# A change to a kernel

A Trainium2 kernel in Tile. Each change is traced through the code before it is run; then its result is given, and at the end why.

## The inputs

From the reference program:

~~~python
D_MODEL = 1024
BATCH = 1
SEQ = 512
DEPTH = 1
D_MIX = D_MODEL
D_RNN = D_MIX // 2
RNN_BLOCKS = 8
RNN_BW = D_RNN // RNN_BLOCKS
CONV_W = 4
RG_C = 8.0
D_ATT = D_MIX - D_RNN
HEAD_DIM = 64
N_HEADS = D_ATT // HEAD_DIM
Q_BLOCK = 128
D_FF = 2816
N_IN = 2 * D_RNN + 3 * D_ATT
EPS = 1e-6
kernel_name = "hybrid_rglru_stickbreaking_macaron"
_drawn_inputs = setup_inputs
def setup_inputs(seed: int = 0) -> dict:
    key = jax.random.key(seed)
    ks = jax.random.split(key, 24)
    f32 = jnp.float32
    def nrm(k, shape, scale):
        return jax.random.normal(k, shape, f32) * scale
    def gain(k, n):
        return 1.0 + 0.02 * jax.random.normal(k, (DEPTH, n), f32)
    a_base = jax.random.uniform(ks[13], (DEPTH, D_RNN), f32, 0.9, 0.999)
    s = a_base ** (1.0 / RG_C)
    rg_lambda = jnp.log(s) - jnp.log1p(-s)
    return {
        "x": nrm(ks[0], (BATCH, SEQ, D_MODEL), 1.0),
        "ffn1_norm": gain(ks[1], D_MODEL),
        "ffn1_w_gate": nrm(ks[2], (DEPTH, D_MODEL, D_FF), D_MODEL ** -0.5),
        "ffn1_w_up": nrm(ks[3], (DEPTH, D_MODEL, D_FF), D_MODEL ** -0.5),
        "ffn1_w_down": nrm(ks[4], (DEPTH, D_FF, D_MODEL), D_FF ** -0.5),
        "mix_norm": gain(ks[5], D_MODEL),
        "w_in": nrm(ks[6], (DEPTH, D_MODEL, N_IN), D_MODEL ** -0.5),
        "conv_w": nrm(ks[7], (DEPTH, CONV_W, D_RNN), CONV_W ** -0.5),
        "conv_b": nrm(ks[8], (DEPTH, D_RNN), 0.01),
        "rg_w_a": nrm(ks[9], (DEPTH, RNN_BLOCKS, RNN_BW, RNN_BW), RNN_BW ** -0.5),
        "rg_b_a": nrm(ks[10], (DEPTH, D_RNN), 0.01),
        "rg_w_x": nrm(ks[11], (DEPTH, RNN_BLOCKS, RNN_BW, RNN_BW), RNN_BW ** -0.5),
        "rg_b_x": nrm(ks[12], (DEPTH, D_RNN), 0.01),
        "rg_lambda": rg_lambda,
        "q_norm": gain(ks[14], HEAD_DIM),
        "k_norm": gain(ks[15], HEAD_DIM),
        "rnn_out_norm": gain(ks[16], D_RNN),
        "attn_out_norm": gain(ks[17], D_ATT),
        "w_out": nrm(ks[18], (DEPTH, D_MIX, D_MODEL), D_MIX ** -0.5),
        "ffn2_norm": gain(ks[19], D_MODEL),
        "ffn2_w_gate": nrm(ks[20], (DEPTH, D_MODEL, D_FF), D_MODEL ** -0.5),
        "ffn2_w_up": nrm(ks[21], (DEPTH, D_MODEL, D_FF), D_MODEL ** -0.5),
        "ffn2_w_down": nrm(ks[22], (DEPTH, D_FF, D_MODEL), D_FF ** -0.5),
    }
def setup_inputs(seed=0):
    import zlib
    import numpy as np
    out = dict(_drawn_inputs(seed))
    spreads = {}
    factors = {'ffn1_norm': 5.355,
     'mix_norm': 2.892,
     'rg_b_a': 64.0,
     'rg_b_x': 64.0,
     'q_norm': 8.0,
     'k_norm': 8.0,
     'rnn_out_norm': 133.124,
     'attn_out_norm': 137.052,
     'ffn2_norm': 30.559,
     'conv_b': 6.765}
    for name, (base, spread) in spreads.items():
        noise = np.random.default_rng([zlib.crc32(name.encode()), seed]).standard_normal(out[name].shape)
        drawn = base * np.exp(spread * noise) if base else spread * noise
        out[name] = __import__('jax').numpy.asarray(drawn.astype(out[name].dtype))
    for name, factor in factors.items():
        out[name] = (out[name] * factor).astype(out[name].dtype)
    return out
~~~

## The kernel

This version passes the check below.

~~~python
from contextlib import ExitStack, nullcontext
import concourse.bass as bass
import concourse.tile as tile
from concourse import mybir
from concourse.masks import make_identity
from concourse._compat import with_exitstack
F32 = mybir.dt.float32
F32R = mybir.dt.float32r
BF16 = mybir.dt.bfloat16
AF = mybir.ActivationFunctionType
ALU = mybir.AluOpType
PSUM = bass.MemoryType.PSUM
P = 128
T = 512
D = 1024
KD = D // P
DFF = 2816
NF = DFF // P
DR = 512
NJ = DR // P
NB = T // P
HD = 64
NH = 8
EPS = 1e-6
RG_C = 8.0
PLAIN = 6
CHUNKS = [6, 6, 6, 4]
TH = T // 2
WARM = 9
STEPS = "ZFZFZWZFWZWFZWZPWZFWZWZPWZFWZWPWFCWFPCCSCR"
C_G1, C_GM, C_G2 = 0, 8, 16
C_CW, C_CB, C_BA, C_BX, C_LAM = 24, 40, 44, 48, 52
C_RN, C_AN, C_QN, C_KN = 56, 60, 64, 65
NVEC = 66
@with_exitstack
def hybrid_layer_kernel(
    ctx: ExitStack,
    tc: tile.TileContext,
    xT: bass.AP,
    vecs: bass.AP,
    wg1: bass.AP,
    wu1: bass.AP,
    wd1: bass.AP,
    w_rg: bass.AP,
    w_qkv: bass.AP,
    w_gate: bass.AP,
    w_out: bass.AP,
    wg2: bass.AP,
    wu2: bass.AP,
    wd2: bass.AP,
    out: bass.AP,
):
    nc = tc.nc
    const = ctx.enter_context(tc.tile_pool(name="const", bufs=1))
    wpool = ctx.enter_context(tc.tile_pool(name="wpool", bufs=3))
    xpool = ctx.enter_context(tc.tile_pool(name="xpool", bufs=1))
    stat = ctx.enter_context(tc.tile_pool(name="stat", bufs=2))
    banks = {}
    def psum(name, **tags):
        if banks:
            banks.pop("stack").close()
        banks["stack"] = ExitStack()
        banks["pool"] = banks["stack"].enter_context(
            tc.tile_pool(name=f"ps_{name}", bufs=1, space=PSUM, reuse_waits="tile")
        )
        banks["tags"] = tags
    def f32(ap):
        return ap.bitcast(F32)
    def bank(name, tag="b"):
        return banks["pool"].tile([P, T], F32, tag=tag, name=name, bufs=banks["tags"][tag])
    mhalf = const.tile([P, 8], F32, tag="mhalf", name="mhalf")
    nc.vector.memset(mhalf, -0.5)
    vec = const.tile([P, NVEC], F32, tag="vec", name="vec")
    nc.scalar.dma_start(vec, vecs)
    warm = const.tile([P, 8], F32, tag="warm", name="warm")
    nc.scalar.activation(warm, mhalf, AF.Sigmoid)
    ones = const.tile([P, P], F32, tag="ones", name="ones")
    nc.vector.memset(ones, 1.0)
    ident = const.tile([P, P], F32, tag="ident", name="ident")
    make_identity(nc, ident)
    fut = const.tile([P, P], F32, tag="fut", name="fut")
    nc.vector.memset(fut, 0.0)
    nc.gpsimd.affine_select(
        out=fut, in_=fut, pattern=[[-1, P]], compare_op=ALU.is_gt, fill=-1e30, base=0, channel_multiplier=1
    )
    halves_b = []
    for src, n in ((ident, "ident_b"), (fut, "fut_b")):
        t = const.tile([P, 2, P], BF16, tag=n, name=n)
        for half in range(2):
            for to in range(2):
                nc.vector.tensor_copy(t[to * HD : (to + 1) * HD, half, :], src[half * HD : (half + 1) * HD, :])
        halves_b.append(t)
    ident_b, fut_b = halves_b
    x = [xpool.tile([P, T], F32, tag=f"x{k}", name=f"x{k}") for k in range(KD)]
    def weights(src, name, n=KD * P, rows=1):
        raw = wpool.tile([P, n], F32, tag="wr", name=f"r_{name}")
        nc.sync.dma_start(raw if rows == 1 else raw.rearrange("p (k m) -> p k m", k=rows), src)
        return parts(raw, name, n)
    def parts(raw, name, n):
        hi = wpool.tile([P, n], F32R, tag="wh", name=f"h_{name}", bufs=4)
        nc.scalar.copy(hi, raw)
        lo = wpool.tile([P, n], F32R, tag="wl", name=f"l_{name}", bufs=4)
        nc.vector.tensor_sub(lo, raw, f32(hi))
        return hi, lo
    def weights_early(*args):
        with tc.high_priority(offset=200):
            return weights(*args)
    def mm3(out_, wh, wl, ah, al, start, stop):
        nc.tensor.matmul(out_, wh, ah, start=start, stop=False)
        nc.tensor.matmul(out_, wh, al, start=False, stop=False)
        return nc.tensor.matmul(out_, wl, ah, start=False, stop=stop)
    class Normed:
        def __init__(self, name):
            self.name = name
            self.h, self.l = {}, {}
            self.acc = None
        def add(self, xk, gain, j):
            n = self.name
            h = xpool.tile([P, T], F32R, tag="xh", name=f"xh_{n}{j}", bufs=8)
            high = nc.scalar.activation(h, xk, AF.Copy, scale=gain)
            l = xpool.tile([P, T], F32R, tag="xl", name=f"xl_{n}{j}", bufs=8)
            nc.vector.scalar_tensor_tensor(
                l, xk, gain, f32(h), op0=ALU.mult, op1=ALU.subtract
            )
            self.h[j], self.l[j] = h, l
            return high
        def square(self, xk, j, engine=None):
            n = self.name
            if self.acc is None:
                self.acc = stat.tile([P, T], F32, tag="sqa", name=f"sqa_{n}", bufs=1)
                nc.scalar.activation(self.acc, xk, AF.Square)
            else:
                sq = stat.tile([P, T], F32, tag="sq", name=f"sq_{n}{j}")
                nc.scalar.activation(sq, xk, AF.Square)
                (engine or nc.gpsimd).tensor_add(self.acc, self.acc, sq)
        def rsqrt(self, dim, tag="y"):
            n = self.name
            pt = self.pt = bank(f"pst_{n}", tag)
            for b in range(NB):
                self.summed = nc.tensor.matmul(
                    pt[:, b : b + 1],
                    self.acc[:, b * P : (b + 1) * P],
                    ones[:, 0:1],
                    start=True,
                    stop=True,
                )
            m = stat.tile([P, NB], F32, tag="m", name=f"m_{n}")
            nc.vector.tensor_scalar(
                m, pt[:, 0:NB], 1.0 / dim, EPS, op0=ALU.mult, op1=ALU.add
            )
            r = stat.tile([P, NB], F32, tag="r", name=f"r_{n}")
            nc.gpsimd.tensor_tensor(r, m, mhalf[:, 0:NB], op=ALU.pow)
            self.r = r
        def spread(self, same=False):
            n, r = self.name, self.r
            pt = self.pt if same else bank(f"psr_{n}", "y")
            for b in range(NB):
                self.spreading = nc.tensor.transpose(
                    pt[:, b * P : (b + 1) * P], r[:, b : b + 1].to_broadcast([P, P]), ident
                )
            rb = stat.tile([P, T], F32, tag="rb", name=f"rb_{n}", bufs=1)
            nc.scalar.copy(rb, pt)
            self.rb = rb
    B11, B21, B22, T1, T2, T3, T4 = range(7)
    def ffn(name, xn, wg, wu, wd, first, done):
        def products(f, between=None, tag="b"):
            n = f"{name}{f}"
            c = f % 2 * KD * P
            gh, gl = weights(wg[f // 2][:, c : c + KD * P], f"g{n}")
            uh, ul = weights(wu[f // 2][:, c : c + KD * P], f"u{n}")
            pg, pu = (bank(f"{p}{n}", tag) for p in ("pg", "pu"))
            each = ((pg, gh, gl), (pu, uh, ul))
            order = [(e, k) for e in each for k in range(KD)]
            if f == 0:
                order = [(e, k) for k in range(KD) for e in each]
            for i, ((pt, wh, wl), k) in enumerate(order):
                s = slice(k * P, (k + 1) * P)
                mm3(pt, wh[:, s], wl[:, s], xn.h[k], xn.l[k], k == 0, k == KD - 1)
                if between and i == KD - 1:
                    between()
            return pg, pu
        if first:
            ahead = first()
            ahead.append(products(len(ahead), tag="y"))
        else:
            ahead = [products(0), products(1)]
            xn.rsqrt(D)
            ahead.append(products(len(ahead), xn.spread, "y"))
        rb = xn.rb
        with tc.tile_pool(name=f"ffn_{name}", bufs=1, reuse_waits="tile") as fp:
            def flat(ap):
                return ap.rearrange("p c t -> p (c t)")
            def pair_tiles(p):
                n = f"{name}{p}"
                g = fp.tile([P, 4, TH], F32, tag="g", name=f"gg{n}", bufs=2)
                u = fp.tile([P, 4, TH], F32, tag="u", name=f"uu{n}")
                return g, u
            def split(u, p, i):
                n = f"{name}{p}"
                h = fp.tile([P, 2, T], F32R, tag=f"hh{i}", name=f"hh{n}")
                l = fp.tile([P, 2, T], F32R, tag=f"hl{i}", name=f"hl{n}")
                for t in range(2):
                    src = flat(u[:, 2 * t : 2 * t + 2, :])
                    nc.scalar.copy(h[:, t, :], src)
                    nc.vector.tensor_sub(l[:, t, :], src, f32(h[:, t, :]))
                return [(h[:, t, :], l[:, t, :]) for t in range(2)]
            def plain(p, i):
                g, u = pair_tiles(p)
                for t in range(2):
                    f = 2 * p + t
                    if f == len(ahead):
                        ahead.append(products(f))
                    gg, uu = flat(g[:, 2 * t : 2 * t + 2, :]), flat(u[:, 2 * t : 2 * t + 2, :])
                    pg, pu = ahead[f]
                    nc.vector.tensor_mul(gg, pg, rb)
                    nc.scalar.activation(gg, gg, AF.Silu)
                    nc.vector.tensor_mul(uu, pu, rb)
                    last = nc.vector.tensor_mul(uu, uu, gg)
                    if f < PLAIN - 2:
                        plain.last = last
                return split(u, p, i)
            held = {}
            def operands():
                extra = [6]
                def tiles(n):
                    if extra[0]:
                        extra[0] -= 1
                        i = extra[0]
                        return [fp.tile([P, 2, TH], F32R, tag=f"x{c}{i}", name=f"x{c}_{n}") for c in "hl"]
                    return [
                        xpool.tile([P, 2, TH], F32R, tag=f"x{c}", name=f"x{c}_{n}", bufs=8) for c in "hl"
                    ]
                for k in range(KD // 2):
                    n = f"s{name}{k}"
                    b = fp.tile([P, 8, TH], F32, tag="b", name=f"b{n}")
                    for kk, o in ((2 * k, b[:, 0:2, :][:, ::-1, :]), (2 * k + 1, b[:, 2:4, :])):
                        h, l = (f32(p[kk]).rearrange("p (c t) -> p c t", c=2) for p in (xn.h, xn.l))
                        nc.vector.tensor_add(o, h, l)
                        nc.vector.tensor_mul(o, o, rb.rearrange("p (c t) -> p c t", c=2))
                    nc.vector.tensor_sub(
                        b[:, 4:8:2, :], b[:, 1:4:2, :], b[:, 0:1, :].to_broadcast([P, 2, TH])
                    )
                    for o, t, m in ((5, 4, 3), (7, 5, 2)):
                        nc.vector.scalar_tensor_tensor(
                            b[:, o, :], b[:, t, :], -1.0, b[:, m, :], op0=ALU.mult, op1=ALU.subtract
                        )
                    for s in (B11, B22, T2, T4):
                        if s == T4 and k % 2:
                            h, l, o = *operands.last, 1
                        else:
                            h, l = tiles(f"{n}_{s}")
                            o = 0
                        w = 1 if s == T4 else 2
                        if w == 1:
                            operands.last = h, l
                        src = b[:, s + 1 : s + 1 + w, :]
                        nc.scalar.copy(h[:, o : o + w, :], src)
                        nc.vector.tensor_sub(l[:, o : o + w, :], src, f32(h[:, o : o + w, :]))
                        for i in range(w):
                            held[k, s + i] = h[:, o + i, :], l[:, o + i, :]
            def matrix(w, c, p):
                n = f"{c}{name}{p}"
                q = 4 * P
                raw = fp.tile([P, 4, q], F32, tag="raw", name=f"r{n}", bufs=3)
                nc.sync.dma_start(raw, w[p].rearrange("p (s w) -> p s w", s=4))
                sums = fp.tile([P, 3, q], F32, tag="sums", name=f"s{n}", bufs=2)
                with tc.issue_after(plain.last.ins):
                    nc.vector.tensor_add(sums[:, 1, :], raw[:, 2, :], raw[:, 0, :])
                s1 = raw[:, 0, :]
                nc.vector.tensor_add(s1, s1, raw[:, 1, :])
                nc.vector.tensor_add(sums[:, 0, :], raw[:, 2, :], s1)
                nc.vector.tensor_add(sums[:, 2, :], raw[:, 3, :], sums[:, 0, :])
                groups = [
                    [raw[:, 2:4, :]],
                    [sums[:, 0:1, :], raw[:, 0:1, :]],
                    [sums[:, 1:3, :]],
                    [raw[:, 1:2, :]],
                ]
                ws = []
                def get(group):
                    if group < len(ws):
                        return ws[group]
                    width = sum(a.shape[1] for a in groups[group]) * q
                    hi = wpool.tile([P, width], F32R, tag="wh", name=f"h_{n}{group}", bufs=4)
                    lo = wpool.tile([P, width], F32R, tag="wl", name=f"l_{n}{group}", bufs=4)
                    o = 0
                    for a in groups[group]:
                        a = flat(a)
                        to = slice(o, o + a.shape[1])
                        nc.scalar.copy(hi[:, to], a)
                        nc.vector.tensor_sub(lo[:, to], a, f32(hi[:, to]))
                        o += a.shape[1]
                    ws.append((hi, lo))
                    return hi, lo
                px, py = (bank(f"p{i}{n}", "b")[:, :TH] for i in "xy")
                def product(pt, group, half, b, start):
                    wh, wl = get(group)
                    for k in range(KD // 2):
                        s = slice((half * 4 + k) * P, (half * 4 + k + 1) * P)
                        bh, bl = held[k, b]
                        for i, (l, r) in enumerate(((wh, bh), (wh, bl), (wl, bh))):
                            nc.tensor.matmul(
                                pt, l[:, s], r, start=start and k == 0 and i == 0,
                                stop=k == KD // 2 - 1 and i == 2, skip_group_check=True,
                            )
                return [
                    (px, 0, 0, B11, True), (py, 0, 1, B21, True),
                    (px, 1, 0, T2, False), (py, 1, 1, T1, True),
                    (px, 2, 0, T3, False), (py, 2, 1, B22, False),
                    (px, 3, 0, T4, False),
                ], product
            def fast(p, i):
                g, u = pair_tiles(p)
                def keep(o, c):
                    def after(pt):
                        nc.scalar.copy(o[:, c, :], pt)
                    return after
                def add(o, c):
                    def after(pt):
                        nc.vector.tensor_add(o[:, c, :], pt, o[:, c, :])
                    return after
                def last_gate(pt):
                    nc.scalar.activation(g[:, 2, :], pt, AF.Silu, scale=-1.0)
                both = {}
                for c, w, o, end in (("g", wg, g, last_gate), ("u", wu, u, keep(u, 2))):
                    after = [keep(o, 0), add(o, 0), keep(o, 1), keep(o, 3), add(o, 3), add(o, 1), end]
                    steps, product = matrix(w, c, p)
                    both[c] = [(product, *z) for z in zip(steps, after)]
                for c in "g0 g1 u0 u1 g2 g3 u2 u3 g4 g5 u4 g6 u5 u6".split():
                    product, step, after = both[c[0]][int(c[1])]
                    product(*step)
                    after(step[0])
                    if c == "g5":
                        nc.scalar.activation(flat(g[:, 0:2, :]), flat(g[:, 0:2, :]), AF.Silu)
                        nc.scalar.activation(g[:, 3, :], g[:, 3, :], AF.Silu, scale=-1.0)
                nc.vector.tensor_mul(u[:, 0:2, :], u[:, 0:2, :], g[:, 0:2, :])
                nc.vector.scalar_tensor_tensor(
                    u[:, 2:4, :], u[:, 2:4, :], -1.0, g[:, 2:4, :], op0=ALU.mult, op1=ALU.mult
                )
                return split(u, p, i)
            f0 = 0
            for nf in CHUNKS:
                hs = []
                for i in range(nf // 2):
                    p = f0 // 2 + i
                    hs += (plain if 2 * p < PLAIN else fast)(p, i)
                last = f0 + nf == NF
                for k in range(KD):
                    n = f"{name}{f0}_{k}"
                    per = 2 if last else 1
                    if k % per == 0:
                        src = wd[k : k + per, :, f0 * P : (f0 + nf) * P].rearrange("k p m -> p k m")
                        two = weights(src, f"d{n}", per * nf * P, per)
                    wh, wl = (w[:, k % per * nf * P : (k % per + 1) * nf * P] for w in two)
                    cuts = (0, 3 * P, T) if last and done is None and k == KD - 1 else (0, T)
                    for t0, t1 in zip(cuts, cuts[1:]):
                        t = slice(t0, t1)
                        pt = bank(f"pd{n}_{t0}", "y")
                        for i in range(nf):
                            s = slice(i * P, (i + 1) * P)
                            mm3(pt[:, t], wh[:, s], wl[:, s], hs[i][0][:, t], hs[i][1][:, t], i == 0, i == nf - 1)
                        nc.vector.scalar_tensor_tensor(
                            x[k][:, t], pt[:, t], 0.5, x[k][:, t], op0=ALU.mult, op1=ALU.add
                        )
                        if last and done is None:
                            nc.sync.dma_start(out[:, k, t], x[k][:, t])
                    if last and done is not None:
                        done(k)
                if f0 == 0:
                    operands()
                f0 += nf
    psum("ffn_a", b=4, y=4)
    pt = bank("warm")
    for _ in range(WARM):
        nc.tensor.matmul(pt[:, :P], ones, ones, start=True, stop=True)
    n1 = Normed("a")
    def first_products():
        with tc.tile_pool(name="first", bufs=1, reuse_waits="tile") as fi:
            ws = [(w, f) for f in range(3) for w in (wg1, wu1)]
            raw, hi, lo, pts = [], [], [], []
            last = None
            for i in range(len(ws)):
                raw.append(fi.tile([P, KD * P], F32, tag=f"wr{i}", name=f"first_r{i}"))
                hi.append(fi.tile([P, KD * P], F32R, tag=f"wh{i}", name=f"first_h{i}"))
                lo.append(fi.tile([P, KD * P], F32R, tag=f"wl{i}", name=f"first_l{i}"))
                pts.append(bank(f"first_p{i}", "by"[i // 4]))
            for kk in range(KD // 2):
                s = slice(2 * kk * P, (2 * kk + 2) * P)
                nc.sync.dma_start(x[2 * kk], xT[:, 2 * kk, :])
                for i, (w, f) in enumerate(ws):
                    nc.sync.dma_start(raw[i][:, s], w[f // 2][:, f % 2 * KD * P :][:, s])
                nc.sync.dma_start(x[2 * kk + 1], xT[:, 2 * kk + 1, :])
            for kk in range(KD // 2):
                s = slice(2 * kk * P, (2 * kk + 2) * P)
                ks = (2 * kk, 2 * kk + 1)
                for k in ks:
                    n1.add(x[k], vec[:, C_G1 + k : C_G1 + k + 1], k)
                    if k == ks[0]:
                        for i in range(len(ws)):
                            if i == 0 or kk == 0 and i % 2 == 0:
                                nc.vector.tensor_copy(hi[i][:, s], raw[i][:, s])
                            else:
                                copied = nc.scalar.copy(hi[i][:, s], raw[i][:, s])
                                last = copied if kk == 1 else last
                        for i in range(len(ws)):
                            nc.vector.tensor_sub(lo[i][:, s], raw[i][:, s], f32(hi[i][:, s]))
                if kk == KD // 2 - 2:
                    with tc.issue_after(last.ins):
                        for k in range(KD):
                            n1.square(x[k], k, nc.vector)
                for k in ks:
                    s = slice(k * P, (k + 1) * P)
                    if k == KD - 1:
                        n1.rsqrt(D)
                    for wp, xp in ((hi, n1.h), (hi, n1.l), (lo, n1.h)):
                        if k == KD - 1 and wp is lo:
                            n1.spread()
                        for i in range(len(ws)):
                            nc.tensor.matmul(
                                pts[i],
                                wp[i][:, s],
                                xp[k],
                                start=k == 0 and wp is hi and xp is n1.h,
                                stop=k == KD - 1 and wp is lo,
                            )
        return [(pts[i], pts[i + 1]) for i in range(0, len(ws), 2)]
    nm = Normed("m")
    def into(norm, c, squares=True):
        def done(k):
            done.last = norm.add(x[k], vec[:, c + k : c + k + 1], k)
            if squares:
                norm.square(x[k], k)
        return done
    ffn("a", n1, wg1, wu1, wd1, first_products, into(nm, C_GM))
    psum("mix", b=6, y=2)
    mix = ctx.enter_context(ExitStack())
    mp = mix.enter_context(tc.tile_pool(name="mix", bufs=2, reuse_waits="tile"))
    lam = vec[:, C_LAM : C_LAM + NJ]
    sm = [mp.tile([P, NJ], F32, tag=f"lam{i}", name=f"lam{i}", bufs=1) for i in range(5)]
    nc.scalar.activation(sm[0], lam, AF.Abs)
    nc.scalar.activation(sm[0], sm[0], AF.Sigmoid, scale=-1.0)
    nc.vector.tensor_scalar(sm[1], sm[0], -1.0, 2.0, op0=ALU.mult, op1=ALU.add)
    nc.vector.reciprocal(sm[1], sm[1])
    nc.vector.tensor_mul(sm[1], sm[1], sm[0])
    nc.vector.tensor_mul(sm[2], sm[1], sm[1])
    nc.vector.tensor_scalar(sm[3], sm[2], 1.0 / 17, 1.0 / 15, op0=ALU.mult, op1=ALU.add)
    for d in (13, 11, 9, 7, 5, 3, 1):
        nc.vector.tensor_mul(sm[3], sm[3], sm[2])
        nc.vector.tensor_scalar_add(sm[3], sm[3], 1.0 / d)
    nc.vector.tensor_mul(sm[3], sm[3], sm[1])
    nc.vector.tensor_scalar(sm[4], lam, -1.0, 0.0, op0=ALU.mult, op1=ALU.max)
    nc.vector.scalar_tensor_tensor(sm[4], sm[3], 2.0, sm[4], op0=ALU.mult, op1=ALU.add)
    half_c = mp.tile([P, NJ], F32, tag="half_c", name="half_c", bufs=1)
    nc.vector.tensor_scalar_mul(half_c, sm[4], RG_C / 2)
    neg_c = mp.tile([P, NJ], F32, tag="neg_c", name="neg_c", bufs=1)
    nc.vector.tensor_scalar_mul(neg_c, sm[4], -RG_C)
    gq = mp.tile([P, 1], F32, tag="gq", name="gq", bufs=1)
    nc.vector.tensor_scalar_mul(gq, vec[:, C_QN : C_QN + 1], HD**-0.5)
    gk = vec[:, C_KN : C_KN + 1]
    def weights_gate():
        raw = wpool.tile([P, NJ * P], F32, tag="wr", name="gate_r")
        nc.sync.dma_start(raw, w_gate)
        hi = rp.tile([P, NJ * P], F32R, tag="gate_h", name="gate_h", bufs=1)
        nc.scalar.copy(hi, raw)
        lo = rp.tile([P, NJ * P], F32R, tag="gate_l", name="gate_l", bufs=1)
        nc.vector.tensor_sub(lo, raw, f32(hi))
        return hi, lo
    def v1(c):
        return vec[:, c : c + 1]
    rnn = ExitStack()
    rp = rnn.enter_context(tc.tile_pool(name="rnn", bufs=1, reuse_waits="tile"))
    tau = rp.tile([P, NJ, T], F32, tag="tau", name="tau")
    dec = rp.tile([P, NJ, T], F32, tag="dec", name="dec")
    ix, gel, conv, box = [], [], [], {}
    def project(j, between=None):
        ws = [weights_early(w_rg[c], f"{n}{j}") for c, n in ((j, "xr"), (NJ + j, "ga"))]
        pts = [bank(f"p{n}{j}", "y" if (j, n) == (0, "ga") else "b") for n in ("xr", "ga")]
        order = [(i, k) for i in range(2) for k in range(KD)]
        if j == 0:
            order = [(i, k) for k in range(KD) for i in range(2)]
        for i, k in order:
            s = slice(k * P, (k + 1) * P)
            (wh, wl), ks = ws[i], [kk for ii, kk in order if ii == i]
            mm3(pts[i], wh[:, s], wl[:, s], nm.h[k], nm.l[k], k == ks[0], k == ks[-1])
            if between and (i, k) == order[KD - 1]:
                between()
        return pts
    def convolve(j, pr, pg):
        xr = rp.tile([P, T + 3], F32, tag="xr", name=f"xr{j}")
        nc.vector.memset(xr[:, 0:3], 0.0)
        nc.vector.tensor_mul(xr[:, 3:], pr, nm.rb)
        g = rp.tile([P, T], F32, tag=f"gel{j}", name=f"gel{j}")
        nc.vector.tensor_mul(g, pg, nm.rb)
        xc = rp.tile([P, T], F32, tag="xc", name=f"xc{j}", bufs=2)
        nc.gpsimd.tensor_scalar(
            xc, xr[:, 3:], v1(C_CW + 3 * NJ + j), v1(C_CB + j), op0=ALU.mult, op1=ALU.add
        )
        for w in range(3):
            nc.vector.scalar_tensor_tensor(
                xc, xr[:, w : w + T], v1(C_CW + w * NJ + j), xc, op0=ALU.mult, op1=ALU.add
            )
        xch = rp.tile([P, T], F32R, tag="xch", name=f"xch{j}", bufs=2)
        nc.scalar.copy(xch, xc)
        xcl = rp.tile([P, T], F32R, tag="xcl", name=f"xcl{j}", bufs=2)
        nc.vector.tensor_sub(xcl, xc, f32(xch))
        conv.append((xc, xch, xcl))
        g2 = rp.tile([P, T], F32, tag="g2", name=f"g2{j}")
        nc.scalar.activation(g2, g, AF.Square)
        k0 = 2.0 * (2.0 / 3.141592653589793) ** 0.5
        engine = nc.vector if j == NJ - 1 else nc.gpsimd
        engine.tensor_scalar(g2, g2, k0 * 0.044715, k0, op0=ALU.mult, op1=ALU.add)
        engine.tensor_mul(g2, g2, g)
        box["gelu"] = nc.scalar.activation(g2, g2, AF.Sigmoid)
        nc.gpsimd.tensor_mul(g, g, g2)
        gel.append(g)
    def gate(j, after=None):
        xc, xch, xcl = conv[j]
        s = slice(j * P, (j + 1) * P)
        pts = [bank(f"pa{j}_{half}", "y") for half in range(2)]
        halves = [slice(half * HD, (half + 1) * HD) for half in range(2)]
        with tc.issue_after(after.ins) if after else nullcontext():
            for n, (w, y) in enumerate(((gate_h, xch), (gate_h, xcl), (gate_l, xch))):
                for pt, rows in zip(pts, halves):
                    box["gated"] = nc.tensor.matmul(pt, w[rows, s], y[rows, :], start=n == 0, stop=n == 2)
        i = rp.tile([P, T], F32, tag=f"ix{j}", name=f"ix{j}")
        for pt, own, other in zip(pts, halves, halves[::-1]):
            nc.scalar.activation(dec[own, j, :], pt[own, :], AF.Sigmoid, bias=vec[own, C_BA + j : C_BA + j + 1])
            box["gate"] = nc.scalar.activation(
                i[own, :], pt[other, :], AF.Sigmoid, bias=vec[other, C_BX + j : C_BX + j + 1]
            )
        with tc.issue_after(box["gelu"].ins):
            box["tanh"] = nc.scalar.activation(tau[:, j, :], dec[:, j, :], AF.Tanh, scale=half_c[:, j : j + 1])
        nc.gpsimd.tensor_mul(i, i, xc)
        ix.append(i)
    yrh, yrl = [], []
    yn = Normed("r")
    def recur():
        with tc.issue_after(box["tanh"].ins):
            for j in range(NJ):
                last = nc.scalar.activation(dec[:, j, :], dec[:, j, :], AF.Exp, scale=neg_c[:, j : j + 1])
        with tc.issue_after(last.ins):
            for j in range(NJ):
                last = nc.scalar.activation(tau[:, j, :], tau[:, j, :], AF.Sqrt)
        with tc.issue_after(last.ins):
            nc.scalar.activation(warm, mhalf, AF.Sigmoid)
        for j in range(NJ):
            nc.vector.tensor_mul(ix[j], ix[j], tau[:, j, :])
            nc.vector.scalar_tensor_tensor(
                ix[j], dec[:, j, :], 1.0, ix[j], op0=ALU.add, op1=ALU.mult
            )
            nc.vector.tensor_tensor_scan(
                tau[:, j, :], dec[:, j, :], ix[j], 0.0, op0=ALU.mult, op1=ALU.add
            )
            nc.vector.tensor_mul(gel[j], gel[j], tau[:, j, :])
            yn.square(gel[j], j, nc.vector)
    def rnn_out():
        yn.spread(same=True)
        for j in range(NJ):
            nc.vector.tensor_mul(gel[j], gel[j], yn.rb)
            h = xpool.tile([P, T], F32R, tag="xh", name=f"yrh{j}", bufs=8)
            nc.scalar.activation(h, gel[j], AF.Copy, scale=v1(C_RN + j))
            l = xpool.tile([P, T], F32R, tag="xl", name=f"yrl{j}", bufs=8)
            nc.vector.scalar_tensor_tensor(
                l, gel[j], v1(C_RN + j), f32(h), op0=ALU.mult, op1=ALU.subtract
            )
            yrh.append(h)
            yrl.append(l)
    def weights_out(k, c, n):
        src = w_out[k : k + n, :, c * DR : (c + 1) * DR].rearrange("k p m -> p k m")
        wh, wl = weights_early(src, f"o{c}_{k}", n * DR, n)
        return [[p[:, i * DR : (i + 1) * DR] for p in (wh, wl)] for i in range(n)]
    qkT = {}
    for n in "qk":
        for p in "hl":
            qkT[n + p] = mp.tile([P, NJ, T], F32R, tag=f"{n}T{p}", name=f"{n}T{p}", bufs=1)
    v = []
    def project_qkv(c, n, between):
        pts = [bank(f"p{n}{b}", "y" if n == "v" and b > 1 else "b") for b in range(NB)]
        done, after = 0, None
        for kk in range(KD // 2):
            wh, wl = (weights if n == "v" and kk == 0 else weights_early)(w_qkv[c, kk], f"{n}{kk}")
            ks = (2 * kk, 2 * kk + 1)
            order = [(k, b) for k in ks for b in range(NB)]
            if kk == KD // 2 - 1 or n == "v" and kk == 0:
                order = [(k, b) for b in range(NB) for k in ks]
            for k, b in order:
                t = slice(b * P, (b + 1) * P)
                s = slice((k % 2) * DR, (k % 2 + 1) * DR)
                with tc.issue_after(after.ins) if after else nullcontext():
                    last = mm3(pts[b], nm.h[k][:, t], nm.l[k][:, t], wh[:, s], wl[:, s], k == 0, k == KD - 1)
                done += 1
                if done in between:
                    after = between[done](last) or after
        return pts
    def heads(ap):
        return ap.rearrange("p (h d) -> p h d", h=NH)
    def norm_heads(n, pts):
        nats = []
        for b in range(NB):
            rb = nm.r[:, b : b + 1]
            sq = rp.tile([P, DR], F32, tag="nsq", name=f"nsq{n}{b}", bufs=1)
            nc.scalar.activation(sq, pts[b], AF.Square, scale=rb)
            m = stat.tile([P, NH], F32, tag="m8", name=f"m8{n}{b}")
            nc.vector.tensor_reduce(m, heads(sq), axis=mybir.AxisListType.X, op=ALU.add)
            nc.vector.tensor_scalar(m, m, 1.0 / HD, EPS, op0=ALU.mult, op1=ALU.add)
            r = stat.tile([P, NH], F32, tag="r8", name=f"r8{n}{b}")
            nc.gpsimd.tensor_tensor(r, m, mhalf, op=ALU.pow)
            tag, bufs = ("nat", 3) if n == "q" else (("xch", "xcl")[b % 2], 2)
            nat = rp.tile([P, DR], F32, tag=tag, name=f"nat{n}{b}", bufs=bufs)
            nc.vector.scalar_tensor_tensor(
                heads(nat),
                heads(pts[b]),
                rb,
                r.unsqueeze(2).to_broadcast([P, NH, HD]),
                op0=ALU.mult,
                op1=ALU.mult,
            )
            nats.append(nat)
        return nats
    def turn(n, nats, blocks=range(NB), after=None):
        for b in blocks:
            nat = nats[b]
            pt = bank(f"pt{n}{b}")
            with tc.issue_after(after.ins) if after else nullcontext():
                for j in range(NJ):
                    s = slice(j * P, (j + 1) * P)
                    last = nc.tensor.transpose(pt[:, s], nat[:, s], ident)
            gain = gq if n == "q" else gk
            dh = qkT[n + "h"][:, :, b * P : (b + 1) * P]
            dl = qkT[n + "l"][:, :, b * P : (b + 1) * P]
            src = pt.rearrange("p (j t) -> p j t", j=NJ)
            nc.scalar.activation(dh, src, AF.Copy, scale=gain)
            nc.vector.scalar_tensor_tensor(
                dl, src, gain, f32(dh), op0=ALU.mult, op1=ALU.subtract
            )
        return last
    pj = [project(0)]
    nm.rsqrt(D)
    pj.append(project(1, nm.spread))
    gate_h, gate_l = weights_gate()
    convolve(0, *pj[0])
    convolve(1, *pj[1])
    pq = project_qkv(0, "q", {16: lambda last: gate(0), 28: lambda last: gate(1)})
    nq = norm_heads("q", pq)
    pj.append(project(2))
    convolve(2, *pj[2])
    turn("q", nq)
    pj.append(project(3, lambda: gate(2)))
    convolve(3, *pj[3])
    def gate_and_recur(last):
        gate(3, last)
        recur()
        return box["gated"]
    pk = project_qkv(1, "k", {3: gate_and_recur})
    first_out = weights_out(0, 0, 2)
    nk = norm_heads("k", pk)
    pv = project_qkv(
        2,
        "v",
        {
            10: lambda last: yn.rsqrt(DR, "b"),
            14: lambda last: rnn_out(),
            19: lambda last: turn("k", nk, (0, 1), last),
            21: lambda last: turn("k", nk, (2,), last),
            24: lambda last: turn("k", nk, (3,), last),
        },
    )
    for b in range(NB):
        rb = nm.r[:, b : b + 1]
        v.append(mp.tile([P, DR], F32, tag=f"v{b}", name=f"v{b}", bufs=1))
        nc.scalar.activation(v[b], pv[b], AF.Copy, scale=rb)
    rnn.close()
    psum("att", z=4, w=2, o=1, y=1)
    def weigh_out(pt, ws, yh, yl, js):
        wh, wl = ws
        for j in js:
            s = slice(j * P, (j + 1) * P)
            last = mm3(pt, wh[:, s], wl[:, s], yh[j], yl[j], j == 0, j == NJ - 1)
        return last
    W = 3 * P
    with tc.tile_pool(name="att", bufs=2, reuse_waits="tile") as ap:
        yah, yal = [], []
        na = Normed("t")
        marks = {}
        for qbs in ((3,), (2,), (1, 0)):
            w = sum(qb + 1 for qb in qbs) * P
            m = ap.tile([P, 2 * w], F32, tag=f"m{qbs[0]}", name=f"marks{qbs[0]}", bufs=1)
            nc.gpsimd.memset(m, 0.0)
            for head in range(2):
                c = head * w
                for qb in qbs:
                    c += (qb + 1) * P
                    if c < 2 * w:
                        nc.gpsimd.memset(m[:, c - 1 : c], 1.0)
            marks[qbs] = m
        last = []
        def step():
            return tc.issue_after(last[-1].ins) if last else nullcontext()
        def weigh(qbs, pair):
            pzs = [bank(f"pz{qbs[0]}_{h}", "z") for h in pair]
            col = 0
            for qb in qbs:
                n = (qb + 1) * P
                nn = max(n, 256)
                for a, b in (("qh", "kh"), ("qh", "kl"), ("ql", "kh")):
                    with step():
                        for i, h in enumerate(pair):
                            rows = slice(i * HD, (i + 1) * HD)
                            both = nc.tensor.matmul(
                                pzs[i][:, col : col + nn],
                                qkT[a][rows, h // 2, qb * P : (qb + 1) * P],
                                qkT[b][rows, h // 2, :nn],
                                start=a + b == "qhkh",
                                stop=False,
                            )
                    last.append(both)
                for half in range(2):
                    with step():
                        for i in range(2):
                            rows = slice(i * HD, (i + 1) * HD)
                            both = nc.tensor.matmul(
                                pzs[i][:, col + n - P : col + n],
                                ident_b[rows, half, :],
                                fut_b[rows, half, :],
                                start=False,
                                stop=half == 1,
                            )
                    last.append(both)
                col += n
            u = f"{qbs[0]}_{pair[0]}"
            s = ap.tile([P, 2, col], F32, tag="s", name=f"s{u}")
            be = ap.tile([P, 2, col], F32, tag="be", name=f"be{u}", bufs=3)
            rest = ap.tile([P, 2, col], F32, tag="rest", name=f"rest{u}", bufs=1)
            for i in range(2):
                left = nc.scalar.activation(s[:, i, :], pzs[i][:, :col], AF.Sigmoid, scale=-1.0)
            with tc.issue_after(left.ins):
                for i in range(2):
                    nc.scalar.activation(be[:, i, :], pzs[i][:, :col], AF.Sigmoid)
            flat = [t.rearrange("p h c -> p (h c)") for t in (s, be, rest)]
            n = 2 * col - 1
            nc.vector.tensor_tensor_scan(
                flat[2][:, :n][:, ::-1],
                flat[0][:, 1:][:, ::-1],
                marks[qbs][:, 1:][:, ::-1],
                1.0,
                op0=ALU.mult,
                op1=ALU.max,
            )
            nc.vector.tensor_mul(flat[1][:, :n], flat[1][:, :n], flat[2][:, :n])
            return be
        def turn_weights(qbs, be, ws):
            nb = sum(qb + 1 for qb in qbs)
            pws = [bank(f"pw{qbs[0]}_{i}", "w") for i in range(2)]
            for i, (pw, wt) in enumerate(zip(pws, ws)):
                with step():
                    for b in range(nb):
                        turned = nc.tensor.transpose(
                            pw[:, b * P : (b + 1) * P], be[:, i, b * P : (b + 1) * P], ident
                        )
                last.append(turned)
                c = 0
                for qb in qbs:
                    n = qb + 1
                    src = pw[:, c * P : (c + n) * P].rearrange("p (b q) -> p b q", b=n)
                    first = max(qb - 2, 0) * P
                    q = slice(qb * P - first, (qb + 1) * P - first)
                    to = wt[:, first : first + 4 * W].rearrange("p (b q) -> p b q", b=4)[:, :n, q]
                    nc.scalar.copy(to, src)
                    c += n
        def attend(pair, py, ws):
            for b in range(NB):
                with step():
                    for i, h in enumerate(pair):
                        both = nc.tensor.matmul(
                            py[i * HD : (i + 1) * HD, b * P :],
                            v[b][:, h * HD : (h + 1) * HD],
                            ws[i][:, b * W + b * P : b * W + T],
                            start=b == 0,
                            stop=b == NB - 1,
                        )
                last.append(both)
        def take(j, py):
            gain = v1(C_AN + j)
            h = xpool.tile([P, T], F32R, tag="xh", name=f"yah{j}", bufs=8)
            nc.scalar.activation(h, py, AF.Copy, scale=gain)
            l = xpool.tile([P, T], F32R, tag="xl", name=f"yal{j}", bufs=8)
            na.square(py, j, nc.vector)
            nc.vector.scalar_tensor_tensor(l, py, gain, f32(h), op0=ALU.mult, op1=ALU.subtract)
            yah.append(h)
            yal.append(l)
        pairs = [(h, h + 1) for h in range(0, NH, 2)]
        units = [(qbs, pair) for pair in pairs for qbs in ((3,), (2,), (1, 0))]
        scored, turned, ws, done_p = [], 0, {}, 0
        out_r, begun, pending = [], [], (first_out, [])
        def next_weights(c):
            if not pending[c]:
                pending[c].extend(weights_out((len(out_r), len(begun))[c], c, 2))
            return pending[c].pop(0)
        def begin(tag):
            w = next_weights(1)
            pt = bank(f"po1_{len(begun)}", tag)
            with step():
                last.append(weigh_out(pt, w, yah, yal, range(NJ - 1)))
            begun.append((pt, w))
        for what in STEPS:
            if what == "Z":
                scored.append(weigh(*units[len(scored)]))
            elif what == "W":
                qbs, pair = units[turned]
                if pair not in ws:
                    ws[pair] = [ap.tile([P, 4 * W + P], F32, tag="wt", name=f"wt{h}", bufs=4) for h in pair]
                turn_weights(qbs, scored[turned], ws[pair])
                turned += 1
            elif what == "F":
                w = next_weights(0)
                pt = bank(f"po0_{len(out_r)}", "w" if len(out_r) == 1 else "o")
                with step():
                    both = weigh_out(pt, w, yrh, yrl, range(NJ))
                last.append(both)
                k = len(out_r)
                out_r.append(ap.tile([P, T], F32, tag="yo", name=f"yr{k}", bufs=2))
                nc.scalar.copy(out_r[k], pt)
                nc.vector.tensor_add(x[k], out_r[k], x[k])
            elif what == "C":
                begin("z")
            elif what == "S":
                with step():
                    na.rsqrt(DR)
                last.append(na.summed)
            elif what == "R":
                with step():
                    na.spread()
                last.append(na.spreading)
            else:
                py = bank(f"py{done_p}", "y")
                attend(pairs[done_p], py, ws[pairs[done_p]])
                take(done_p, py)
                done_p += 1
        n2 = Normed("b")
        done = into(n2, C_G2, squares=False)
        for k in range(KD):
            if k == len(begun):
                begin("zw"[k % 2])
            pt, w = begun[k]
            with step():
                last.append(weigh_out(pt, w, yah, yal, [NJ - 1]))
            tmp = ap.tile([P, T], F32, tag="yo", name=f"yo{k}", bufs=2)
            nc.vector.tensor_mul(tmp, pt, na.rb)
            nc.vector.tensor_add(x[k], tmp, x[k])
            done(k)
        with tc.issue_after(done.last.ins):
            for k in range(KD):
                n2.square(x[k], k)
    mix.close()
    psum("ffn_b", y=4, b=4)
    ffn("b", n2, wg2, wu2, wd2, None, None)
    banks["stack"].close()
_INS = [
    "xT", "vecs", "wg1", "wu1", "wd1", "w_rg", "w_qkv", "w_gate", "w_out", "wg2", "wu2", "wd2",
]
def _layout(x, ffn1_norm, ffn1_w_gate, ffn1_w_up, ffn1_w_down, mix_norm, w_in,
            conv_w, conv_b, rg_w_a, rg_b_a, rg_w_x, rg_b_x, rg_lambda,
            q_norm, k_norm, rnn_out_norm, attn_out_norm, w_out,
            ffn2_norm, ffn2_w_gate, ffn2_w_up, ffn2_w_down):
    import numpy as np
    def cols(v):
        return np.asarray(v).reshape(-1, P).T
    def by_block(w):
        k, n = w.shape
        return w.reshape(k // P, P, n // P, P).transpose(2, 1, 0, 3).reshape(n // P, P, k)
    def by_pairs(w):
        o = by_block(w).reshape(NF, P, KD, P)
        o = np.concatenate([o[:, :, 0::2], o[:, :, 1::2]], axis=2).reshape(NF, P, KD * P)
        o = np.concatenate([o[1::2], o[0::2]], axis=2)
        b = by_block(w)
        o[: PLAIN // 2] = np.concatenate([b[0:PLAIN:2], b[1:PLAIN:2]], axis=2)
        return o
    w = np.asarray(w_in)[0]
    qkv = w[:, 2 * DR :].reshape(KD // 2, 2, P, 3, DR).transpose(3, 0, 2, 1, 4)
    def gates(a, x):
        a, x = np.asarray(a)[0], np.asarray(x)[0]
        o = np.empty((P, NJ, P), a.dtype)
        for n in range(2 * NJ):
            r = (n % 2) * HD
            o[r : r + HD, n // 2, r : r + HD] = a[n]
            o[r : r + HD, n // 2, HD - r : 2 * HD - r] = x[n]
        return o.reshape(P, NJ * P)
    def swapped(v):
        return np.asarray(v).reshape(-1, 2, HD)[:, ::-1].reshape(-1)
    vecs = np.concatenate(
        [
            cols(ffn1_norm[0]), cols(mix_norm[0]), cols(ffn2_norm[0]), cols(conv_w[0]),
            cols(conv_b[0]), cols(rg_b_a[0]), cols(swapped(rg_b_x[0])), cols(rg_lambda[0]),
            cols(rnn_out_norm[0]), cols(attn_out_norm[0]),
            cols(np.tile(np.asarray(q_norm[0]), 2)), cols(np.tile(np.asarray(k_norm[0]), 2)),
        ],
        axis=1,
    )
    a = {
        "xT": np.asarray(x)[0].T.reshape(KD, P, T).transpose(1, 0, 2),
        "vecs": vecs,
        "w_rg": by_block(w[:, : 2 * DR]),
        "w_qkv": qkv.reshape(3, KD // 2, P, 2 * DR),
        "w_gate": gates(rg_w_a, rg_w_x),
        "w_out": by_block(np.asarray(w_out)[0]),
        "wg1": by_pairs(np.asarray(ffn1_w_gate)[0]),
        "wu1": by_pairs(np.asarray(ffn1_w_up)[0]),
        "wd1": by_block(np.asarray(ffn1_w_down)[0]),
        "wg2": by_pairs(np.asarray(ffn2_w_gate)[0]),
        "wu2": by_pairs(np.asarray(ffn2_w_up)[0]),
        "wd2": by_block(np.asarray(ffn2_w_down)[0]),
    }
    return {n: np.ascontiguousarray(a[n]) for n in _INS}
def kernel(**inputs):
    import numpy as np
    import concourse.bacc as bacc
    from concourse.bass_utils import run_bass_kernel_spmd
    laid = _layout(**inputs)
    nc = bacc.Bacc("TRN2", target_bir_lowering=False, num_devices=1)
    arrays, args = {}, []
    for name in _INS:
        a = laid[name]
        arrays[f"in_{name}"] = a
        args.append(nc.dram_tensor(f"in_{name}", a.shape, mybir.dt.from_np(a.dtype), kind="ExternalInput").ap())
    args.append(nc.dram_tensor("out_yT", (P, KD, T), F32, kind="ExternalOutput").ap())
    with tile.TileContext(nc, schedule_with_timeline_sim=True) as tc:
        hybrid_layer_kernel(tc, *args)
    r = run_bass_kernel_spmd(nc, [arrays], core_ids=[0])
    y = np.asarray(r.results[0]["out_yT"])
    return np.ascontiguousarray(y.transpose(1, 0, 2).reshape(D, T).T.reshape(1, T, D))
~~~

## The check

Each version is built for the chip and then run in the instruction-level simulator with its race detector on. The run must end, and the outputs must be finite and agree with the reference within bounds. A version can fail by a data race, a semaphore race, a deadlock, NaN or inf, wrong values, a read of memory that it has not written, or a refusal by the build. The simulator fills memory that was never written with NaN and refuses most reads of bytes that still belong to an earlier tile. Tile gives a tile its slot at its first write; tiles of one tag take their slots in the order in which the code first writes them, while other ready work may be reordered; a deadlock over slots is found when the kernel is built. The race detector takes semaphore waits and drains, with what follows from them, as order. Queue order serves between TensorE's matmuls and transposes, except in the row-tile case below; on another engine it does not order a compute instruction's write after an earlier compute instruction's read, whatever the distance. It also counts as data races, when nothing orders them, two engines on one PSUM bank and 32-partition quadrant, reads included; two matmuls from different row tiles of one tiling mode into one bank and quadrant; and two Pool instructions in which different Q7 cores both read or both write the same 16 partitions, the cores being counted from each operand's start partition. A wait on an engine's compute instruction covers its earlier compute instructions. Most reads of SBUF or PSUM bytes last written under another tensor's name are refused, padding included.

## Change 1, to the kernel above

~~~diff
--- before.py
+++ after.py
@@ -26,6 +26,7 @@
 PLAIN = 6
 CHUNKS = [6, 6, 6, 4]
 TH = T // 2
+BETWEEN = (0, 2, 4, 6, 8, 10, 11, 12)
 WARM = 9
 STEPS = "ZFZFZWZFWZWFZWZPWZFWZWZPWZFWZWPWFCWFPCCSCR"
 C_G1, C_GM, C_G2 = 0, 8, 16
@@ -309,7 +310,7 @@
                     (px, 2, 0, T3, False), (py, 2, 1, B22, False),
                     (px, 3, 0, T4, False),
                 ], product
-            def fast(p, i):
+            def fast(p, i, between):
                 g, u = pair_tiles(p)
                 def keep(o, c):
                     def after(pt):
@@ -326,7 +327,10 @@
                     after = [keep(o, 0), add(o, 0), keep(o, 1), keep(o, 3), add(o, 3), add(o, 1), end]
                     steps, product = matrix(w, c, p)
                     both[c] = [(product, *z) for z in zip(steps, after)]
-                for c in "g0 g1 u0 u1 g2 g3 u2 u3 g4 g5 u4 g6 u5 u6".split():
+                between = iter(between)
+                for z, c in enumerate("g0 g1 u0 u1 g2 g3 u2 u3 g4 g5 u4 g6 u5 u6".split()):
+                    if z in BETWEEN:
+                        next(between, lambda: None)()
                     product, step, after = both[c[0]][int(c[1])]
                     product(*step)
                     after(step[0])
@@ -338,14 +342,11 @@
                     u[:, 2:4, :], u[:, 2:4, :], -1.0, g[:, 2:4, :], op0=ALU.mult, op1=ALU.mult
                 )
                 return split(u, p, i)
-            f0 = 0
-            for nf in CHUNKS:
-                hs = []
-                for i in range(nf // 2):
-                    p = f0 // 2 + i
-                    hs += (plain if 2 * p < PLAIN else fast)(p, i)
+            def down(f0, nf, hs):
                 last = f0 + nf == NF
-                for k in range(KD):
+                two = None
+                def block(k):
+                    nonlocal two
                     n = f"{name}{f0}_{k}"
                     per = 2 if last else 1
                     if k % per == 0:
@@ -366,9 +367,22 @@
                             nc.sync.dma_start(out[:, k, t], x[k][:, t])
                     if last and done is not None:
                         done(k)
-                if f0 == 0:
+                return [lambda k=k: block(k) for k in range(KD)]
+            f0, rest = 0, []
+            for nf in CHUNKS:
+                hs = []
+                for i in range(nf // 2):
+                    p = f0 // 2 + i
+                    hs += plain(p, i) if 2 * p < PLAIN else fast(p, i, rest)
+                    rest = []
+                rest = down(f0, nf, hs)
+                f0 += nf
+                if f0 <= PLAIN or f0 == NF:
+                    for step in rest:
+                        step()
+                    rest = []
+                if f0 == PLAIN:
                     operands()
-                f0 += nf
     psum("ffn_a", b=4, y=4)
     pt = bank("warm")
     for _ in range(WARM):
~~~

### Trace

1. The diff, hunk by hunk.
 - Hunk 1 adds the constant `BETWEEN`, eight positions from 0 to 12.
 - Hunk 2 gives `fast` a third parameter `between`.
 - Hunk 3 numbers the 14 Strassen-like steps with `z` and calls one callback before each step whose `z` is in `BETWEEN`. It touches PE order, tags `wr`, `wh`, `wl`, PSUM tag `y`, and `x[k]`.
 - Hunk 4 turns the loop over `k` into `block(k)` inside `down(f0, nf, hs)`, with `two` as a nonlocal.
 - Hunk 5 returns eight lambdas, carries them in `rest`, runs them at once if `f0 <= PLAIN or f0 == NF`, and moves the `operands()` test.

2. Control flow, with CHUNKS = [6, 6, 6, 4] and NF = 22.
 - Trip 1: pairs 0, 1, 2 are plain. `rest = down(0, 6, hs)`, f0 becomes 6, 6 <= 6 runs all eight blocks, `rest` is emptied, and `operands()` runs. The old code also ran it once, after the blocks of chunk 0.
 - Trip 2: `fast(3, 0, [])`, `fast(4, 1, [])`, `fast(5, 2, [])`. `rest = down(6, 6, hs)`, f0 = 12, deferred.
 - Trip 3: `fast(6, 0, rest)` receives eight blocks, then pairs 7 and 8 get an empty list. `down(12, 6, hs)`, f0 = 18, deferred.
 - Trip 4: `fast(9, 0, rest)`, then `fast(10, 1, [])`. `down(18, 4, hs)`, f0 = 22 == NF, so all eight run at once.
 
 Are any blocks dropped? `BETWEEN` has eight members, all below 14, and there are eight blocks, so the iterator is emptied exactly. With an empty list, `next(between, lambda: None)()` does nothing. All 32 blocks run.

3. Python binding. Does a late block see a later chunk's variables? `f0`, `nf`, `hs` are parameters of `down`, so the loop's later `f0 += nf` and `hs = []` rebind other names. `lambda k=k` fixes k. `two = None` is in `down`, and `nonlocal two` finds it. With per = 2 (chunk 3 only), k = 0 sets `two` and k = 1 reuses it, run consecutively. The `z` of the list comprehension in `both[c]` has its own scope. The names `n` and the tile names are as before, each formed once.

4. The operand tiles `hh{i}` and `hl{i}`, pool bufs 1. Does the deferred read of chunk 1's tiles meet chunk 2's overwrite? `fast(6, 0, rest)` ends in `return split(u, p, i)`, which calls `fp.tile(... tag="hh0")` and writes it. The last block is emitted at z = 12, before steps 12 and 13 and before `split`. So all 48 `hs` reads of hh0 (8 blocks, 2 slices, 3 products) precede the new tile in program order; its first write waits for the old tile's release, which depends on all accessors. hh1 and hh2 are overwritten later still, by pairs 7 and 8. In trip 4, hh0 and hh1 follow the same order, and hh2 is never rewritten there. The deferred reads therefore see the proper values.

5. Could that wait close a cycle? The copy into hh0 waits for block 7's matmuls. Block 7 needs `two` (DMA, copy, subtract), chunk 1's finished tiles, and a `y` bank. None depends on pair 6's `split`. No cycle.

6. Tags `wh` and `wl`, 4 slots each. First writes in trip 3, with d for down weights and g/u followed by the group: d0, g0, d1, u0, d2, g1, d3, u1, d4, g2, d5, u2, d6, g3, d7, u3. Which tile is held while others are taken? Group g0 serves z = 0, 1; u0 serves 2, 3; g1 serves 4, 5; u1 serves 6, 7; g2 serves 8, 9, with no d between the two uses. Group u2 is the exception: `u4` is z = 10 and `u5` is z = 12, with d6, g3 and d7 taken in between. That makes u2, d6, g3, d7: four tiles for four slots. The fifth, u3, is first written at z = 13, whose `get` comes after u5's `product`. Tag u3 takes whichever of the four slots comes free first, waiting only for matmuls already emitted. Even with nothing reclaimed early, the count just fits. The deadlock question closes on u5 preceding u3.

7. Tag `wr`, 3 slots. Each block takes one of 768 columns and frees it after its copy and subtract; Strassen matrices use `raw` in `fp` instead. `matrix` for both g and u is emitted before z = 0, so in code order two `raw` DMAs come before d0's DMA. The `raw` slots wait on pair 5's `get` copies, all earlier. The `sums` slots (2) wait likewise on pair 5. DVE's sums thus depend on nothing in the deferred blocks.

8. PSUM. `px` and `py` take tag `b`; two matrices make four tiles, and b = 4 in both `psum("ffn_a", b=4, y=4)` and `psum("ffn_b", y=4, b=4)`. They stay open across the blocks. Do the blocks' matmuls break the open groups? Blocks use `bank(f"pd...", "y")`, other banks, and the Trainium skill's PSUM page says a first matmul clears bits only over its own 2 KiB bank and quadrants written. So the clearing by pd's `start` at i == 0 leaves px's bits alone. The partial reads by `add` and `keep` between steps touch px and py as before. Each pd tile is consumed by its own block's `scalar_tensor_tensor`, so four y banks recycle. The ahead products in y were consumed by pair 2 in `plain`.

9. Accumulation into `x[k]`. Chunk 1 block k, chunk 2 block k and chunk 3 block k come in that order, each a read and write on VectorE under the tile's own name, so Tile orders them. Does anyone read `x[k]` too early? `done(k)` and `out` DMAs sit under `last`, true only for f0 = 18, which runs at once after chunk 2's blocks finished inside `fast(9, ...)`. In the first FFN `norm.add` takes `xh` slots held by `operands`; the last readers of `held` are pair 10's steps, before any `done`.

10. Values and coverage. The down products use the same weight slices `wd[k : k + per, :, f0 * P : (f0 + nf) * P]` with the same `hs`. Chunk 3's `hs` has four entries for nf = 4. The final cut at k = KD - 1 with `done is None` is inside `block` unchanged. Silu on g at `"g5"` still follows `after` for g5. The new interleaving adds no operand, engine or shape, and no allocation size grows.

11. Weighing. No step found a lost block, a stale read or a wait cycle. The riskiest new access is the deferred read of hh0 against pair 6's `split`, closed by position 12 preceding `return split(u, p, i)`; next is the four-slot fit of `wh` and `wl` at z = 10 to 13, closed by u5 coming before u3. The forecast is that the version passes, with some residual risk in the scheduler's handling of the tight slots.

Verdict before the run: it passes the check (chance of passing: 90 in 100).

### Result

The version passed the check.

## Why change 1 passed

A near version deadlocked:

~~~text
DeadlockException: Deadlock detected!
Tile hha6_2170 (needed by I-2172, InstTensorCopy from kernel.py::205) is waiting for a slot of tag 'hh0' of pool 'ffn_a' (bufs=1); all of that tag's slots are held by hha3_1218.
Tile uua7_2177 (needed by I-2294, InstTensorCopy from kernel.py::317) is waiting for a slot of tag 'u' of pool 'ffn_a' (bufs=1); all of that tag's slots are held by uua6_1721.
Tile rua9_3099 (needed by I-3100, InstDMACopy from kernel.py::266) is waiting for a slot of tag 'raw' of pool 'ffn_a' (bufs=3); all of that tag's slots are held by rga8_2634, rga9_3090, rua8_2643.
[cut]
~~~

From that version to this one:

~~~diff
--- before.py
+++ after.py
@@ -375,4 +375,5 @@
                     p = f0 // 2 + i
                     hs += plain(p, i) if 2 * p < PLAIN else fast(p, i, rest)
+                    rest = []
                 rest = down(f0, nf, hs)
                 f0 += nf
~~~

The easiest place to break is the single slot of `hh0`. Chunk 1's blocks read pair 3's tile late, while `fast(6, 0, rest)` ends in `split`, which writes the next tile of that tag. Eight callbacks at the eight `BETWEEN` positions use up `rest` by z = 12, before that `split`. Then `rest = []` gives pairs 7 and 8 empty lists.

The near version lacks that inner line. `fast(7, 1, rest)` and `fast(8, 2, rest)` therefore run the same eight blocks again, and they read pair 3's `hs`. The deciding rule is in the Tile semantics and the message: a one-slot tag passes to its next tile only after every access of the old one. So hha6 waits for hha3, as printed, and hha3 waits for blocks placed inside pairs 7 and 8. Pair 7's `u` tile waits for uua6, also printed, and uua6 is freed only when `split` has read it into hha6.

The rest of the cycle is likely. Pair 7's `keep` cannot write uua7, so its later up products stall while holding `wh` and `wl` slots that the repeated blocks need in order.

Emptying `rest` per pair leaves no reader of hha3 after hha6. It also stops repeated additions into `x[k]`; that result was not run.

On a chip. No chip run of this version is shown, and a pass in the simulator leaves that open.

The trace in hindsight. The forecast was right. Steps 2 and 4 decided it: eight callbacks spent inside pair 6, empty lists afterwards, and every read of the old tile ahead of `split`.

Step 4 is false in "all 48 `hs` reads of hh0": the high tile serves two of three products, so 32 reads; 48 counts the matmuls over `hh0` and `hl0` together.

Step 7 is false in "The `raw` slots wait on pair 5's `get` copies": with three slots in turn, pair 6's gate matrix follows pair 4's up matrix; only its up matrix follows pair 5's gate.

Step 8 is false in "The ahead products in y were consumed by pair 2": they are f = 2 and, in the first FFN, also f = 3, both of pair 1.

The pass settles the slot fit of step 6 at build time.

To carry over. When work is deferred as callbacks into a later loop, check that the list is emptied after its one use, and that every deferred read of a one-slot tile comes before the next tile of that tag is first written.
